# A change to a kernel

A Trainium2 kernel in Tile. Each change is traced through the code before it is run; then its result is given, and at the end why.

## The inputs

From the reference program:

~~~python
D_MODEL = 2048
BATCH = 1
SEQ = 256
DEPTH = 1
DEC_BATCH = 8
DEC_SEQ = 4
PAST_LEN = 1024
PAGE_SIZE = 128
D_FF = 5632
RMS_EPS = 1e-6
RW_HEADS = 16
RW_HEAD_DIM = 64
RW_DIM = RW_HEADS * RW_HEAD_DIM
RW_LORA_W = 64
RW_LORA_A = 64
RW_LORA_G = 128
RW_PROJ = 3 * RW_DIM + RW_LORA_W + RW_LORA_A + RW_LORA_G
RW_LN_EPS = 64e-5
NSA_HEADS = 8
NSA_KV_HEADS = 2
NSA_HPG = NSA_HEADS // NSA_KV_HEADS
NSA_HEAD_DIM = 128
NSA_DIM = NSA_HEADS * NSA_HEAD_DIM
NSA_KV_DIM = NSA_KV_HEADS * NSA_HEAD_DIM
CMP_BLOCK = 32
CMP_HID = 256
SEL_BLOCK = 64
TOP_N = 16
WINDOW = 512
N_BUCKETS = 32
REL_MAX_EXACT = 16
REL_MAX_DIST = 1024
Q_BLOCK = 128
NEG_BIG = -1e30
FORCE_BONUS = 1e4
IN_COLS = RW_PROJ + NSA_DIM + 6 * NSA_KV_DIM + 3 * NSA_HEADS + 2 * D_MODEL
kernel_name = "rwkv7_nsa_parallel_macaron_step"
~~~

The reference program's inputs, by name, type and shape:

~~~text
x_prompt: float32 [1, 256, 2048]
x_sample: float32 [8, 4, 2048]
cache_kv: float32 [1, 80, 128, 4, 2, 128]
cache_win: float32 [1, 8, 512, 2, 2, 128]
state_rwkv: float32 [1, 8, 16, 64, 64]
state_shift: float32 [1, 8, 3328]
page_table: int32 [8, 8]
ffn1_pre_g: float32 [1, 2048]
ffn1_post_g: float32 [1, 2048]
ffn1_w1: float32 [1, 2048, 5632]
ffn1_w3: float32 [1, 2048, 5632]
ffn1_w2: float32 [1, 5632, 2048]
mix_pre_g: float32 [1, 2048]
mix_post_g: float32 [1, 2048]
w_in: float32 [1, 2048, 10008]
rw_mu: float32 [1, 3328]
rw_w0: float32 [1, 1024]
rw_w2: float32 [1, 64, 1024]
rw_a0: float32 [1, 1024]
rw_a2: float32 [1, 64, 1024]
rw_g2: float32 [1, 128, 1024]
rw_k_k: float32 [1, 1024]
rw_k_a: float32 [1, 1024]
rw_r_k: float32 [1, 16, 64]
rw_lnx_w: float32 [1, 1024]
rw_lnx_b: float32 [1, 1024]
cmp_pe: float32 [1, 32, 2, 128]
cmp_w1: float32 [1, 2, 4096, 256]
cmp_w2: float32 [1, 2, 256, 128]
w_br_rw: float32 [1, 1024, 2048]
w_br_nsa: float32 [1, 1024, 2048]
w_out: float32 [1, 2048, 2048]
ffn2_pre_g: float32 [1, 2048]
ffn2_post_g: float32 [1, 2048]
ffn2_w1: float32 [1, 2048, 5632]
ffn2_w3: float32 [1, 2048, 5632]
ffn2_w2: float32 [1, 5632, 2048]
rel_bias: float32 [32, 8]
~~~

## The kernel

This version passes the check below. Parts that the changes do not touch are left out, as marked.

~~~python
from contextlib import ExitStack
import numpy as np
import concourse.bass as bass
import concourse.tile as tile
from concourse import mybir
F32 = mybir.dt.float32
F32R = mybir.dt.float32r
I32 = mybir.dt.int32
AF = mybir.ActivationFunctionType
OP = mybir.AluOpType
AX = mybir.AxisListType
PSUM = bass.MemoryType.PSUM
DRAM = bass.MemoryType.DRAM
D = 2048
KT = 16
NP = 256
NS = 32
NT = NP + NS
NB = 8
FF_PARTS = (16, 16, 12)
DECAY_SCALE = 0.5 * float(np.exp(-0.5))
NEG = -1e30
EPS = 1e-6
LN_EPS = 64e-5
QSCALE = 128 ** -0.5
CH = 9
VEC = {}
# ... lines 28 to 32 left out
NVEC = _c
BUCKET_LO = list(range(16)) + [16, 21, 27, 35, 46, 59, 77, 99, 128, 166, 216, 280, 363, 470, 609, 790]
class Ctx:
    pass
def setup(tc, ctx, a):
    nc = tc.nc
    K = Ctx()
    K.tc, K.nc, K.a, K.ctx = tc, nc, a, ctx
    K.queue, K.rate, K.credit = [], 1.0, 0.0
    K.ticks, K.hold = 0, 0
    K.gang = Gang(K)
    K.ahead = lambda: tc.high_priority(offset=4000)
    K.cst = ctx.enter_context(tc.tile_pool(name="cst", bufs=1))
    K.ps = ctx.enter_context(tc.tile_pool(name="ps", bufs=1, space=PSUM))
    K.xnp = ctx.enter_context(tc.tile_pool(name="xnp", bufs=1))
    K.st = ctx.enter_context(tc.tile_pool(name="st", bufs=1))
    K.vec = K.cst.tile([128, NVEC], F32, name="vec")
    nc.sync.dma_start(K.vec, a["vec"])
    K.cg = K.cst.tile([128, CG_W], F32, name="cg")
    K.ident = K.cg[:, 0:128]
    K.mean = K.cg[:, 128:256]
    K.eps = K.cst.tile([128, 2], F32, name="eps")
    nc.vector.memset(K.eps[:, 0:1], EPS)
    nc.vector.memset(K.eps[:, 1:2], LN_EPS)
    K.xhi = K.xnp.tile([128, KT, NT], F32R, name="xhi")
    K.xlo = K.xnp.tile([128, KT, NT], F32R, name="xlo")
    return K
CG_W = 256
def granule(K, src, w=256, n=4):
    nc = K.nc
    raw = K.st.tile([128, 4, 256], F32, name="raw", bufs=3)[:, :n, :w]
    K.last_dma = nc.sync.dma_start(raw, src)
    for q in range(0, n, 2):
        r = raw[:, q:q + 2]
        hi = K.st.tile([128, 2, 256], F32R, name="whi", bufs=4)[:, :, :w]
        nc.scalar.copy(hi, r)
        lo = K.st.tile([128, 2, 256], F32R, name="wlo", bufs=4)[:, :, :w]
        nc.vector.tensor_sub(lo, r, hi.bitcast(F32))
        for k in range(2):
            yield q + k, hi[:, k], lo[:, k]
# ... lines 73 to 86 left out
def force(K):
    r = step(K)
    if r is None:
        K.ticks = K.hold
    return r is not False
def order(K, ins, first):
    K.tc.add_manual_dep(ins, first.name, mybir.DependencyInfo(mybir.DependencyClass.NoSync, mybir.DependencyReason.DATA),
                        reason="order")
class Gang:
    def __init__(self, K):
        self.K, self.on = K, False
        self.block, self.pos = None, 0
        self.ins, self.wrote, self.readers = [], {}, {}
        self.slots, self.dense, self.inside = {}, None, False
    @staticmethod
    def spans(x):
        ap = getattr(x, "bass_ap", None)
        if ap is None:
            return None
        steps = [(int(s), int(n)) for s, n in ap.ap]
        width, rows = int(np.prod(ap.tensor.shape[1:])), steps[0][1]
        base = int(ap.offset)
        part, off = base // width, base % width
        cols = np.array([off])
        for s, n in steps[1:]:
            cols = (cols[:, None] + s * np.arange(n)[None]).ravel()
        return ap.tensor.name, width, slice(part // 32, (part + rows + 31) // 32), cols
    def local(self, x):
        ap = getattr(x, "bass_ap", None)
        return ap is not None and getattr(ap.tensor, "_space", DRAM) != DRAM
# ... lines 117 to 155 left out
    def close(self):
# ... lines 157 to 162 left out
        for at, need in found:
# ... lines 164 to 169 left out
            for v in sorted(need - have):
                self.K.tc.add_manual_dep(self.ins[first][0], self.ins[v][0].name,
# ... lines 172 to 174 left out
def follow(K, ins, first):
    K.tc.add_manual_dep(ins.ins, first.ins.name,
                        mybir.DependencyInfo(mybir.DependencyClass.NoSync, mybir.DependencyReason.DATA), reason="order")
def tick(K):
    K.ticks += 1
    K.credit = min(K.credit + K.rate, max(K.rate, 2.0))
    while K.credit >= 1:
        K.credit -= 1
        if not step(K):
            K.credit = 0.0
def drain(K, left=0):
    while len(K.queue) > left and force(K):
        pass
def chain(*gens):
    for g in gens:
        yield from g
# ... lines 191 to 207 left out
def dense_multi(K, specs, xhi, xlo, nm=2, before=None):
    nc = K.nc
    w = 128 * nm
    accs = [[K.ps.tile([128, 512], F32, name="acc", bufs=4)[:, :NT] for _ in range(nm)] for _ in specs]
    n = len(specs[0])
    for gi in range(n):
# ... lines 214 to 227 left out
def dense(K, grans, xhi, xlo, nm=2):
    return dense_multi(K, [grans], xhi, xlo, nm)[0]
def split_scaled(K, x, hi, lo, g):
    nc = K.nc
    a = nc.scalar.activation(hi, x, AF.Copy, scale=g)
    nc.vector.scalar_tensor_tensor(lo, x, g, hi.bitcast(F32), op0=OP.mult, op1=OP.subtract)
    return a
def split(K, x, hi, lo):
    nc = K.nc
    nc.scalar.copy(hi, x)
    nc.vector.tensor_sub(lo, x, hi.bitcast(F32))
class SumSq:
    def __init__(self, K, pool):
        self.K, self.pool = K, pool
        self.acc, self.last = None, []
    def add(self, x, last=False):
        nc = self.K.nc
        if self.acc is None:
            self.acc = self.pool.tile([128, NT], F32, name="ssacc", bufs=2)
            return nc.scalar.square(self.acc, x)
        sq = self.pool.tile([128, NT], F32, name="sq", bufs=3)
        ins = nc.scalar.square(sq, x)
        if last:
            self.last.append(sq)
        else:
            nc.gpsimd.tensor_tensor(self.acc, self.acc, sq, op=OP.add)
        return ins
    def rstd(self, out, copy=True):
        K = self.K
# ... lines 257 to 259 left out
        for i, t in enumerate(parts):
            for q in range(4):
                nc.tensor.matmul(p[32 * q:32 * q + 32], K.mean[:, 0:32], t[:, 72 * q:72 * q + 72], start=i == 0,
                                 stop=i == len(parts) - 1, tile_position=(0, 32 * q))
        s = self.pool.tile([128, 72], F32, name="std", bufs=1)
        nc.scalar.activation(s, p, AF.Sqrt, bias=K.eps[:, 0:1])
        nc.vector.reciprocal(s, s)
        r = pst(K, "pv")[:, :NT]
        for q in range(4):
            nc.tensor.matmul(r[:, 72 * q:72 * q + 72], K.ident[:, 32 * q:32 * q + 1].to_broadcast([128, 128]), s,
                             start=True, stop=True)
# ... lines 271 to 273 left out
def sqrt_table(K, ss):
    d = ss.pool.tile([128, 1], F32, name="sqrt0", bufs=1)
    K.nc.scalar.activation(d, ss.acc[:, 0:1], AF.Sqrt)
def enter(K, x, pre, pool, rstd, load=None, upd=None):
    ss = SumSq(K, pool)
    g = K.vec[:, VEC[pre]]
    for gi in range(4):
        if load is not None:
            for kt in (4 * gi, 4 * gi + 2):
                K.nc.sync.dma_start(x[:, kt:kt + 2], load[:, kt:kt + 2])
            if gi == 2:
                K.nc.sync.dma_start(K.cg, K.a["cg"])
        for kt in range(4 * gi, 4 * gi + 4):
            if upd is not None:
                upd(kt)
            last = split_scaled(K, x[:, kt], K.xhi[:, kt], K.xlo[:, kt], g[:, kt:kt + 1])
            if kt < 8:
                done = last
        if gi == 3:
            for kt in range(KT):
                sq = ss.add(x[:, kt], kt >= KT - 2)
                if load is not None:
                    follow(K, sq, done)
            ss.rstd(rstd)
        yield
def post_norm(K, x, u, ss, pool):
    nc = K.nc
    rp = pool.tile([128, NT], F32, name="rpost", bufs=1)
    rps = ss.rstd(rp, copy=False)
    def mul(eng, s, r):
        return eng.tensor_tensor(u[:, s], u[:, s], r[:, None, :].to_broadcast([128, s.stop - s.start, NT]), op=OP.mult)
    def add(eng, s):
        return eng.tensor_tensor(x[:, s], x[:, s], u[:, s], op=OP.add)
    return mul, add, rp, rps
def updater(K, x, u, ss, pool):
    nc = K.nc
    mul, add, rp, rps = post_norm(K, x, u, ss, pool)
    last = []
    def upd(kt):
        if kt < 4:
            m = mul(nc.vector, slice(kt, kt + 1), rp if kt else rps)
            if kt:
                follow(K, m, last[-1])
            else:
                nc.scalar.copy(rp, rps)
            last.append(add(nc.vector, slice(kt, kt + 1)))
        elif kt % 2 == 0:
            s = slice(kt, kt + 2)
            mul(nc.gpsimd, s, rp)
            add(nc.vector, s)
# ... lines 324 to 328 left out
    def pair(eng, s, r, queue):
        m = mul(eng, s, r)
        if eng in last:
            follow(K, m, last[eng])
        elif r is rps:
            nc.scalar.copy(rp, rps)
        last[eng] = add(eng, s)
        queue.dma_start(y[:, s], x[:, s])
# ... lines 337 to 342 left out
def first_pair(K, w1, b1, w3, b3, before):
    return dense_multi(K, [[w1[b1, g] for g in range(4)], [w3[b3, g] for g in range(4)]], K.xhi, K.xlo, before=before)
def ffn(K, first, w1, w3, w2, post, pool, rstd):
    tc, nc = K.tc, K.nc
    f = pool.tile([128, KT, NT], F32, name="f")
    hhi = pool.tile([128, 16, NT], F32R, name="hhi")
    hlo = pool.tile([128, 16, NT], F32R, name="hlo")
    gh = pool.tile([128, KT], F32, name="gh", bufs=1)
    nc.scalar.mul(gh, K.vec[:, VEC[post]], 0.5)
    ss = SumSq(K, pool)
    def up(a1, blk):
        us = []
        for m in range(2):
            t = pool.tile([128, NT], F32, name="ut", bufs=3)
            nc.vector.tensor_tensor(t, a1[m], rstd, op=OP.mult)
            nc.scalar.activation(t, t, AF.Silu)
            nc.gpsimd.tensor_tensor(t, t, rstd, op=OP.mult)
            us.append(t)
        return us
    t0 = 0
    for part, nt in enumerate(FF_PARTS):
        for b in range(nt // 2):
# ... lines 365 to 373 left out
            for m in range(2):
                h = pool.tile([128, NT], F32, name="uh", bufs=2)
# ... lines 376 to 394 left out
CR_W = 616
def cr_const():
# ... lines 397 to 403 left out
    for i, w in ((0, np.ones((32, 32), np.float32)), (1, seq)):
# ... lines 405 to 409 left out
        c[:, 288 + 64 * i:352 + 64 * i] = np.tile(blk, (2, 1))
    for b in range(NB):
        own = (s // 4 == b).astype(np.float32)
        c[:, 416 + b] = np.tile(own, 4)
# ... lines 414 to 418 left out
def shift_evac(K, M, acc, ti, pool):
    nc = K.nc
    P = pool.tile([128, 297], F32, name="P", bufs=4)
    nc.gpsimd.memset(P[:, 0:1], 0.0)
    nc.gpsimd.tensor_copy(P[:, 257:297:5], M.shin[:, ti, :])
    nc.vector.tensor_tensor(P[:, 1:257], acc[:, :NP], M.rstd[:, :NP], op=OP.mult)
    ps = P[:, 257:297].rearrange("p (b t) -> p b t", t=5)[:, :, 1:5]
    nc.vector.tensor_tensor(ps, acc[:, NP:].rearrange("p (b t) -> p b t", t=4),
                            M.rstd[:, NP:].rearrange("p (b t) -> p b t", t=4), op=OP.mult)
    nc.gpsimd.tensor_copy(M.shout[:, ti, :], P[:, 256:297:5])
    return P
def shift_mix(K, M, P, ti, out, pool):
    nc = K.nc
    d = pool.tile([128, 296], F32, name="d", bufs=2)
    nc.gpsimd.tensor_tensor(d, P[:, 0:296], P[:, 1:297], op=OP.subtract)
    mu = K.vec[:, VEC["mu"]][:, ti:ti + 1]
    nc.vector.scalar_tensor_tensor(out[:, :NP], d[:, :NP], mu, P[:, 1:257], op0=OP.mult, op1=OP.add)
    ps = P[:, 257:297].rearrange("p (b t) -> p b t", t=5)[:, :, 1:5]
    ds = d[:, NP:].rearrange("p (b t) -> p b t", t=5)[:, :, 1:5]
    nc.vector.scalar_tensor_tensor(out[:, NP:].rearrange("p (b t) -> p b t", t=4), ds, mu, ps,
                                   op0=OP.mult, op1=OP.add)
def rwkv_prep(K, M, pool):
    nc, a = K.nc, K.a
    vec = lambda n: K.vec[:, VEC[n]]
    cr = pool.tile([128, CR_W], F32, name="cr")
    nc.gpsimd.dma_start(cr, a["cr"])
    M.shin = pool.tile([128, 26, 8], F32, name="shin")
    nc.gpsimd.dma_start(M.shin, a["shin"])
    M.shout = pool.tile([128, 26, 9], F32, name="shout")
    wl = [pool.tile([128, 1024], F32R, name="lw%d" % e) for e in range(2)]
# ... lines 449 to 452 left out
    H = [slice(0, 64), slice(64, 128)]
    for e in range(2):
        nc.scalar.copy(wl[e][H[e]], lr[0][H[e]])
        nc.scalar.copy(wl[e][H[1 - e]], lr[1][H[1 - e]])
        nc.vector.tensor_sub(wl[e][H[1 - e]], lr[1][H[1 - e]], wl[e][H[1 - e]].bitcast(F32))
    lx = [pool.tile([128, NT], F32R, name="lx%d" % e) for e in range(2)]
    ll = pool.tile([128, NT], F32R, name="ll")
    half = pool.tile([128, 4, 8], F32, name="half")
# ... lines 461 to 464 left out
    l24 = pool.tile([128, NT], F32, name="l24")
    c9 = lambda t: t.rearrange("p (c t) -> p c t", t=32)
    V = Ctx()
    def t288(name, bufs=1):
        return pool.tile([128, NT], F32, name=name, bufs=bufs)
    vts = [pool.tile([128, 10, 64], F32, name="v%d" % i) for i in range(2)]
    for v in vts:
        nc.gpsimd.memset(v[:, :, 32:64], 0.0)
    def transposes(src, dst):
# ... lines 474 to 476 left out
        for j in range(4):
            with K.ahead():
                K.nc.tensor.transpose(p0[:, 128 * j:128 * j + 128], flat[:, 128 * j:128 * j + 128], K.ident)
        with K.ahead():
            K.nc.tensor.transpose(p1, src[:, 8], K.ident)
        p4 = p0.rearrange("p (j e d) -> p j e d", j=4, e=2)
        for e in range(2):
            for q in range(2):
                eng = nc.scalar.copy if q == e else nc.vector.tensor_copy
                eng(dst[64 * e:64 * e + 64, q:8:2], p4[64 * q:64 * q + 64, :, e])
            nc.scalar.copy(dst[64 * e:64 * e + 64, 8], p1[:, 64 * e:64 * e + 64])
    def gen_lora(P):
        shift_mix(K, M, P[0], 24, l24, pool)
        nc.scalar.activation(l24[0:64], l24[0:64], AF.Tanh)
        for e in range(2):
            for d in range(2):
                nc.scalar.copy(lx[e][H[d]], l24[H[e]])
            nc.vector.tensor_sub(ll[H[e]], l24[H[e]], lx[e][H[e]].bitcast(F32))
        x25 = t288("x25")
        shift_mix(K, M, P[1], 25, x25, pool)
        nc.scalar.activation(x25, x25, AF.Tanh, scale=0.5)
        nc.vector.tensor_scalar(M.sg, x25, 0.5, 0.5, op0=OP.mult, op1=OP.add)
        yield
    def gen_k(j, P):
        V.ks, V.kxs, V.avs, V.pxs, V.kbs = [], [], [], [], []
        sqs = []
        for i in range(2):
# ... lines 504 to 509 left out
            nc.scalar.activation(sq, k, AF.Square, scale=vec("k_k")[:, hp:hp + 1])
            V.ks.append(k), V.kxs.append(kx), sqs.append(sq)
        yield
        pas, V.lws = [], []
        for i in range(2):
            hp = 2 * j + i
            pa = pst(K, "sc")[:, :NT]
            pz = pst(K, "pv" if i else "tp")[:, :NT]
            ws = slice(hp * 128, hp * 128 + 128)
            for e, p in ((1, pa), (0, pz)):
                with K.ahead():
                    K.nc.tensor.matmul(p, wl[e][:, ws], lx[e], start=True, stop=False)
                with K.ahead():
                    K.nc.tensor.matmul(p, wl[e][H[e], ws], ll[H[e]], start=False, stop=True)
            pas.append((pa, pz))
        for i in range(2):
            hp = 2 * j + i
# ... lines 527 to 534 left out
            nc.gpsimd.tensor_tensor(V.ks[i], V.ks[i], m, op=OP.mult)
            V.avs.append(av), V.lws.append(lw)
        yield
        ssp = pst(K, "pv")[:, :72]
        for i in range(2):
            for q in range(4):
                with K.ahead():
                    K.nc.tensor.matmul(ssp[32 * q:32 * q + 32], cr[:, 552 + 32 * i:584 + 32 * i],
                                     sqs[i][:, 72 * q:72 * q + 72], start=i == 0, stop=i == 1, tile_position=(0, 32 * q))
        inv = pool.tile([128, 72], F32, name="inv")
        nc.vector.tensor_scalar(inv, ssp, 1e-24, None, op0=OP.max)
        nc.scalar.activation(inv, inv, AF.Sqrt)
        nc.vector.reciprocal(inv, inv)
        yield
        for i in range(2):
            hp = 2 * j + i
            pb = pst(K, "tp")[:, :NT]
            for q in range(4):
                for e in range(2):
                    sel = K.ident[:, 32 * q + 2 * i + e:32 * q + 2 * i + e + 1].to_broadcast([128, 64])
                    with K.ahead():
                        K.nc.tensor.matmul(pb[64 * e:64 * e + 64, 72 * q:72 * q + 72], sel, inv, start=True, stop=True,
                                         tile_position=(0, 64 * e))
            lw = V.lws[i]
            kk, av, k = V.kxs[i], V.avs[i], V.ks[i]
            nc.vector.tensor_tensor(kk, kk, pb, op=OP.mult)
            nc.gpsimd.tensor_tensor(av, kk, av, op=OP.mult)
            cs = t288("cs")
            nc.vector.tensor_tensor_scan(cs, cr[:, 0:288], lw, 0.0, op0=OP.mult, op1=OP.add)
            nc.gpsimd.tensor_tensor(lw, cs, lw, op=OP.subtract)
            px = t288("px", 2)
            nc.scalar.activation(px, cs, AF.Exp)
            nc.scalar.activation(cs, cs, AF.Exp, scale=-1.0)
            nc.scalar.activation(lw, lw, AF.Exp)
            nc.vector.tensor_tensor(M.KR[:, hp, :, 32:64], c9(lw), c9(kk), op=OP.mult)
            kb = pool.tile([128, CH, 64], F32, name="kb", bufs=2)
            nc.vector.tensor_tensor(kb[:, :, 0:32], c9(cs), c9(k), op=OP.mult)
            nc.gpsimd.tensor_tensor(kb[:, :, 32:64], c9(cs), c9(av), op=OP.mult)
            nc.gpsimd.tensor_copy(M.PC[:, hp, 0:8], px[:, 31:256:32])
            nc.gpsimd.tensor_copy(M.PC[:, hp, 8:16], px[:, 259:288:4])
            V.pxs.append(px), V.kbs.append(kb)
            yield
    def gen_r(j, P):
        rks = []
        for i in range(2):
# ... lines 580 to 584 left out
            nc.vector.scalar_tensor_tensor(rk, r, vec("r_k")[:, hp:hp + 1], V.ks[i], op0=OP.mult, op1=OP.mult)
            rks.append(rk)
        yield
        for i in range(2):
            hp = 2 * j + i
            kb = V.kbs[i]
            pb = pst(K, "tp")[:, :NT]
            with K.ahead():
                K.nc.tensor.matmul(pb, cr[:, 424:552], rks[i], start=True, stop=True)
            nc.scalar.copy(M.bv[:, hp], pb)
            p0 = K.ps.tile([128, 8, 64], F32, name="sc", bufs=2)
            p1 = pst(K, "pv")[:, :64]
            for c in range(CH):
                for e in range(2):
                    s = slice(64 * e, 64 * e + 64)
                    with K.ahead():
                        K.nc.tensor.matmul(p0[s, c] if c < 8 else p1[s], kb[s, c], M.KR[s, hp, c], start=True, stop=True)
# ... lines 602 to 613 left out
    def gen_kbt(j):
        for i in range(2):
            hp = 2 * j + i
            transposes(V.kbs[i], M.KBT[:, hp])
            yield
    def gen_v(j, P):
        for i in range(2):
            hp = 2 * j + i
            v = t288("vn", 2)
            shift_mix(K, M, P[i], 16 + hp, v, pool)
            nc.gpsimd.tensor_tensor(M.bv[:, hp], M.bv[:, hp], v, op=OP.mult)
            nc.gpsimd.tensor_scalar(M.bv[:, hp], M.bv[:, hp], vec("lnx_b")[:, hp:hp + 1], None, op0=OP.add)
            nc.scalar.copy(vts[i][:, 0:9, 0:32], c9(v))
        yield
        for i in range(2):
            transposes(vts[i], M.UV[:, 2 * j + i])
            yield
    def proj(blk):
        acc = dense(K, [a["w_in"][blk, g] for g in range(4)], K.xhi, K.xlo)
        drain(K, 1)
        return acc
    def evac(acc, t0):
        return [shift_evac(K, M, acc[i], t0 + i, pool) for i in range(2)]
    acc, first = M.first
    K.rate = 2.0
# ... lines 639 to 644 left out
def rwkv_solve(K, M):
    tc, nc = K.tc, K.nc
    with tc.tile_pool(name="slv", bufs=1, side="right", reuse_waits="tile") as sp:
        nt = sp.tile([128, 32, 32], F32, name="nt")
        nc.gpsimd.dma_start(nt, M.nd.rearrange("e p c s t -> (e p c) s t"))
        xt = sp.tile([128, 32, 32], F32, name="xt")
        pr = sp.tile([128, 32, 32], F32, name="pr")
# ... lines 652 to 669 left out
def rwkv_core(K, M):
    tc, nc, a = K.tc, K.nc, K.a
    HS = [slice(0, 64), slice(64, 128)]
    LO = [slice(0, 32), slice(64, 96)]
    UP = [slice(32, 64), slice(96, 128)]
    def heads():
        for hp in range(8):
            for e in range(2):
                yield hp, e, slice(hp * 64, hp * 64 + 64)
    def av(m1, c, stop):
        for hp, e, cs in heads():
            with K.ahead():
                K.nc.tensor.matmul(m1[HS[e], cs], M.TT(LO[e], hp, c), M.UV[LO[e], hp, c, :], start=hp == 0, stop=stop,
                                 skip_group_check=True)
    def yout(m1, c, pool, m0=None):
# ... lines 685 to 696 left out
        mean = pool.tile([128, 8], F32, name="mean", bufs=2)
# ... lines 698 to 700 left out
        sq = pool.tile([128, 8, 64], F32, name="km", bufs=2)
        nc.scalar.square(sq, yv)
        nc.vector.tensor_reduce(M.var[:, c, :], sq, axis=AX.X, op=OP.add)
    def inv_std(c0, c1):
        v = M.var[:, c0:c1]
        nc.scalar.activation(v, v, AF.Sqrt, bias=K.eps[:, 1:2], scale=1.0 / 64)
        nc.vector.reciprocal(v, v)
    def scaled(c, eng):
        yv = M.UV[:, :, c, :]
        eng.tensor_tensor(yv, yv, M.var[:, c, :, None].to_broadcast([128, 8, 64]), op=OP.mult)
    finish = rwkv_gate(K, M, inv_std, scaled)
    with tc.tile_pool(name="rc", bufs=1, side="right", reuse_waits="tile") as pool:
        S = None
        s0 = [M.TA[:, :, hp, :] for hp in range(8)]
        def load_state(hp):
            follow(K, nc.sync.dma_start(s0[hp], a["state"][hp]), K.last_dma)
        m1 = pst(K, "sc")
        av(m1, 0, True)
        for c in range(8):
            if c:
# ... lines 721 to 724 left out
                SP = pool.tile([128, 8, 64], F32, name="SP", bufs=1)
                nc.gpsimd.tensor_tensor(SP, S, M.PC[:, :, c:c + 1].to_broadcast([128, 8, 64]), op=OP.mult)
            m1s = pool.tile([128, 512], F32, name="m1s", bufs=1)
# ... lines 728 to 743 left out
            Sn = pool.tile([128, 8, 64], F32, name="S", bufs=1)
# ... lines 745 to 749 left out
            S = Sn
# ... lines 751 to 758 left out
        m0 = pool.tile([128, 8, 64], F32, name="SP", bufs=1)
        for hp in range(8):
# ... lines 761 to 768 left out
            km = pool.tile([128, 8, 64], F32, name="km", bufs=2)
# ... lines 770 to 773 left out
        m1s = pool.tile([128, 512], F32, name="m1s", bufs=1)
# ... lines 775 to 788 left out
        W = M.KR.rearrange("p a c t -> p (a c t)")
        g2 = W[:, 0:1024]
        follow(K, nc.sync.dma_start(g2, a["rw_g2"]), K.last_dma)
        U8 = pool.tile([128, 8, 64], F32, name="S", bufs=1)
# ... lines 793 to 795 left out
        def states():
            for hp in range(8):
                sv = s0[hp]
                um = pool.tile([128, 8, 64], F32, name="km", bufs=2)
# ... lines 800 to 841 left out
CN = {}
# ... lines 843 to 847 left out
CN_W = _c
CN_B = CN["exch"].start
CN_A = CN["sel4"].start
OH_W = 1572
def bucket_rows(dist):
    d = np.maximum(np.asarray(dist), 0)
    b = np.searchsorted(np.array(BUCKET_LO), d, side="right") - 1
    return (b[None] == np.arange(32).reshape((32,) + (1,) * d.ndim)).astype(np.float32)
# ... lines 856 to 858 left out
    row = np.arange(128)
# ... lines 860 to 886 left out
def oh_sample():
    o = np.zeros((4, 32, OH_W), np.float32)
    for t in range(4):
        pos = 1024 + t
        d = np.concatenate([pos - np.arange(1024), pos - 512 - np.arange(512), pos - 31 - 32 * np.arange(32),
                            t - np.arange(4)])
        o[t] = bucket_rows(d)
    return o.reshape(128, OH_W)
def oh_prompt():
    m = np.arange(384)
    o = np.zeros((128, 384 + 512), np.float32)
    o[:32, :384] = bucket_rows(255 - m) * (m <= 255)
    q = np.arange(128)
    d = (np.arange(2) * 128)[:, None, None] + q[None, None, :] - (32 * np.arange(8) + 31)[None, :, None]
    o[:, 384:] = bucket_rows(d).reshape(32, 4, 4, 128).transpose(2, 0, 1, 3).reshape(128, 512)
    return o
def pst(K, name):
    return K.ps.tile([128, 512], F32, name=name, bufs=2 if name == "sc" else 1)
def cn(M, n):
    c = CN[n]
    return M.cnb[:, c] if c.stop <= CN_B else M.cna[:, c.start - CN_B:c.stop - CN_B]
def tables(K, M):
    tc, nc, a = K.tc, K.nc, K.a
    M.plp = tc.tile_pool(name="pl", bufs=1, side="left", reuse_waits="tile")
    pl = M.plp.__enter__()
    M.tlp = tc.tile_pool(name="tl", bufs=1, side="left", reuse_waits="tile")
    tl = M.tlp.__enter__()
    def load(dst, src):
        nc.gpsimd.dma_start(dst, src)
    M.cna = tl.tile([128, CN_A - CN_B], F32, name="cna")
    load(M.cna, a["cn"][:, CN_B:CN_A])
    M.cnb = pl.tile([128, CN_B], F32, name="cnb")
    load(M.cnb, a["cn"][:, 0:CN_B])
    rb = tl.tile([128, 8], F32, name="rb")
    rb2 = M.rb2 = tl.tile([128, 32], F32, name="rb2")
# ... lines 922 to 926 left out
    M.ohp = tl.tile([128, 384 + 512], F32, name="ohp")
    load(M.ohp, a["oh_p"])
    M.oh = tl.tile([128, OH_W], F32, name="oh")
    load(M.oh, a["oh_s"])
    M.pt = pl.tile([1, 64], I32, name="pt")
    load(M.pt, a["page_table"])
    yield 2
    bw = M.bw = tl.tile([128, 128], F32, name="bw")
# ... lines 935 to 943 left out
    tab = tl.tile([8, 384], F32, name="tab")
# ... lines 945 to 948 left out
def nsa_setup(K, M, pool, pa):
    tc, nc, a = K.tc, K.nc, K.a
    M.kct = pool.tile([128, 512], F32, name="kct")
    nc.gpsimd.dma_start(M.kct, M.kcd)
    M.vc = pool.tile([128, 4, 128], F32, name="vc")
    nc.gpsimd.dma_start(M.vc, M.vcd)
    M.hist, M.hist2 = [], []
    M.yn = pool.tile([128, 8, NT], F32, name="yn")
    M.gt = pool.tile([128, 2, 24], F32, name="gt")
    M.vt = pa.tile([128, 2, 4, 128], F32, name="vt")
    M.vn = pool.tile([32, 4, 128], F32, name="vn")
    M.gw = pool.tile([128, 4, 3], F32, name="gw")
    M.bc = pool.tile([128, 2, 8, 8], F32, name="bc")
    M.cs = pool.tile([128, 2, 8, 8], F32, name="cs")
    M.cst = pool.tile([128, 2, 3, 8], F32, name="cst")
    M.cmul = pool.tile([128, 16], F32, name="cmul")
    nc.gpsimd.tensor_copy(M.cmul, cn(M, "cmul"))
    M.SB = pool.tile([128, OH_W], F32, name="SB")
    M.NB = pool.tile([128, 4, 32], F32, name="NB")
    with tc.tile_pool(name="ns", bufs=1, side="right", reuse_waits="tile") as sp:
        gs = sp.tile([32, 24], F32, name="gs")
        bw, oh = M.bw, M.oh
        for i, (t0, n) in enumerate(((0, 128), (128, 128), (256, 32))):
# ... lines 972 to 976 left out
            for v in range(4):
                with K.ahead():
                    K.nc.tensor.transpose(p[:n, v * 128:v * 128 + 128], M.kv[:, (6, 7, 10, 11)[v], t0:t0 + n], K.ident)
            nc.scalar.copy(M.vt[:, i] if i < 2 else M.vn, p[:n].rearrange("p (v d) -> p v d", d=128))
        yield
        p = pst(K, "tp")
# ... lines 983 to 986 left out
        ge = sp.tile([128, 4, 3, 8], F32, name="ge")
        p3 = p[:, :96].rearrange("p (a h) -> p a h", h=8)
        nc.vector.tensor_tensor(ge.rearrange("p k r h -> p (k r) h"), p3,
                                cn(M, "hmask")[:, None, :].to_broadcast([128, 12, 8]), op=OP.mult)
        nc.vector.tensor_reduce(M.gw.rearrange("p k r -> p (k r)"), ge.rearrange("p k r h -> p (k r) h"), axis=AX.X,
                                op=OP.add)
# ... lines 993 to 1001 left out
        nc.vector.tensor_tensor(M.NB.rearrange("p k (b t) -> p (k b) t", t=4),
                                cn(M, "newmask").rearrange("p (k t) -> p k t", t=4),
                                M.SB[:, None, 1568:1572].to_broadcast([128, 32, 4]), op=OP.add)
        yield
def compress_new(K, M):
    tc, nc, a = K.tc, K.nc, K.a
    with tc.tile_pool(name="cp", bufs=1, side="left", reuse_waits="tile") as sp:
        pe = sp.tile([128, 2, 32], F32, name="pe")
        nc.gpsimd.dma_start(pe, a["cmp_pe"])
        cw2 = sp.tile([128, 2, 2, 128], F32, name="cw2")
        nc.gpsimd.dma_start(cw2, a["cmp_w2"])
        sel4 = sp.tile([128, 32], F32, name="sel4")
        nc.gpsimd.dma_start(sel4, a["cn"][:, CN["sel4"]])
        px = sp.tile([128, 528], F32, name="px")
        nc.gpsimd.memset(px[:, 512:528], 0.0)
        part = sp.tile([128, 256], F32, name="part")
        for k in range(2):
            for g in range(2):
                nc.gpsimd.tensor_tensor(px[:, 256 * g:256 * g + 256].rearrange("p (n l) -> p n l", l=32),
                                        M.kv[:, 2 * k + g, 0:256].rearrange("p (n l) -> p n l", l=32),
                                        pe[:, k, :][:, None, :].to_broadcast([128, 8, 32]), op=OP.add)
            for gi in range(8):
                raw = sp.tile([128, 4, 256], F32, name="craw", bufs=2)
                nc.gpsimd.dma_start(raw, a["cmp_w1"][k, gi])
                yield
                p = pst(K, "tp")[:, :256]
                for q in range(4):
                    with K.ahead():
                        K.nc.tensor.matmul(p[32 * q:32 * q + 32], px[:, gi * 4 + q:gi * 4 + q + 497:16], raw[:, q], start=True, stop=True,
                                         tile_position=(0, 32 * q))
                if gi:
                    nc.vector.tensor_tensor(part, p, part, op=OP.add)
                else:
                    nc.vector.tensor_copy(part, p)
            yield
            hid = sp.tile([128, 2, 16], F32, name="hid")
# ... lines 1038 to 1043 left out
            if k == 0:
# ... lines 1045 to 1048 left out
                nc.vector.tensor_copy(M.kcp[:, :, 0:8], pk.rearrange("p (g n) -> p g n", n=8))
            else:
                for g in range(2):
                    pk = pst(K, "tp")[0:8, :128]
# ... lines 1053 to 1056 left out
        yield
def page_loads(K, pt, dst, src, p0, hist, lag=6, pool=False):
    tc, nc = K.tc, K.nc
    n = dst.shape[1]
    eng, kind = (nc.gpsimd, mybir.EngineType.Pool) if pool else (nc.sync, mybir.EngineType.SP)
    ins, vals = nc.values_load_multi_w_load_instructions(pt[0:1, p0:p0 + n], engines=[kind], min_val=0,
                                                         max_val=src.shape[0] - 1)
    for q in ins:
        if not pool:
            follow(K, q, K.last_dma)
        if len(hist) >= lag:
            follow(K, q, hist[-lag])
    for i in range(n):
        hist.append(eng.dma_start(dst[:, i], src[bass.ds(vals[i], 1)].rearrange("a p f -> (a p) f")))
def compress_cache(K, M, sp):
    tc, nc, a = K.tc, K.nc, K.a
    pt = sp.tile([1, 64], I32, name="pt0")
    follow(K, nc.sync.dma_start(pt, a["page_table"]), K.last_dma)
    ppe = sp.tile([128, 2, 32], F32, name="pe0")
    follow(K, nc.sync.dma_start(ppe, a["cmp_pe"]), K.last_dma)
    cw2 = sp.tile([128, 2, 2, 128], F32, name="cw20")
    follow(K, nc.sync.dma_start(cw2, a["cmp_w2"]), K.last_dma)
    hist = []
    v8 = lambda t: t.rearrange("p (a b) -> p a b", b=8)
    for k in range(2):
        for s in range(2):
            raw = sp.tile([128, 32, 256], F32, name="craw", bufs=1)
# ... lines 1084 to 1088 left out
            for gi in range(8):
                for q, hi, lo in granule(K, a["cmp_w1"][k, gi]):
                    l = gi * 4 + q
                    pe = ppe[:, k, l:l + 1]
                    xh = sp.tile([128, 256], F32R, name="cxh", bufs=3)
                    xl = sp.tile([128, 256], F32R, name="cxl", bufs=3)
# ... lines 1095 to 1106 left out
            hid = sp.tile([128, 2, 256], F32, name="chid", bufs=1)
            if k == 0:
# ... lines 1109 to 1112 left out
                kc = sp.tile([128, 256], F32, name="kc", bufs=1)
                nc.vector.tensor_copy(kc, pk)
                nc.gpsimd.dma_start(M.kcd[:, 256 * s:256 * s + 256], kc)
            else:
# ... lines 1117 to 1122 left out
                for pk4 in range(2):
# ... lines 1124 to 1128 left out
                    vc = sp.tile([128, 128], F32, name="kc", bufs=1)
# ... lines 1130 to 1132 left out
def attn_prompt(K, M, pool):
    tc, nc, a = K.tc, K.nc, K.a
    bias = pool.tile([128, 8, 256], F32, name="bias")
    with tc.tile_pool(name="pa0", bufs=1, side="right", reuse_waits="tile") as sp:
        rb, oh = M.rb2, M.ohp
        hk = sp.tile([128, 8, 256], F32, name="hk")
# ... lines 1139 to 1156 left out
    M.biased = True
    units = [(qt, g, br) for qt in range(2) for g in range(2) for br in range(2)]
    def scores(qt, g, br):
# ... lines 1160 to 1162 left out
        s = pool.tile([128, 4, 256], F32, name="ps", bufs=2)[:, :, :nk]
        st = pool.tile([128, 3, 4], F32, name="pst", bufs=2)
# ... lines 1165 to 1183 left out
    for i, (qt, g, br) in enumerate(units):
# ... lines 1185 to 1188 left out
        for kt in range(qt + 1):
# ... lines 1190 to 1193 left out
            pt = pool.tile([128, 512], F32, name="ppt", bufs=2)
# ... lines 1195 to 1203 left out
def attn_prompt_cmp(K, M):
# ... lines 1205 to 1217 left out
    pt = pst(K, "tp")
# ... lines 1219 to 1221 left out
    pt = pt.rearrange("p (h g q n) -> p q g h n", h=4, g=2, q=2)
    for qt in range(2):
        s = M.cs[:, qt]
        st = M.cst[:, qt]
        b8 = lambda t: t[:, :, None].to_broadcast([128, 8, 8])
        nc.vector.tensor_tensor(s.rearrange("p (g h) n -> p g h n", g=2), pt[:, qt, :, :, 0:8],
                                M.bc[:, qt].rearrange("p (g h) n -> p g h n", g=2), op=OP.add)
        nc.vector.tensor_reduce(st[:, 0], s, axis=AX.X, op=OP.max)
        nc.vector.tensor_tensor(s, s, b8(st[:, 0]), op=OP.subtract)
        nc.scalar.activation(s, s, AF.Exp)
        nc.vector.tensor_tensor(s, s, M.cmul[:, 8 * qt:8 * qt + 8][:, None, :].to_broadcast([128, 8, 8]),
                                op=OP.mult)
        nc.vector.tensor_reduce(st[:, 1], s, axis=AX.X, op=OP.add)
# ... lines 1235 to 1237 left out
        nc.vector.tensor_tensor(s, s, b8(st[:, 2]), op=OP.mult)
        ss.append(s)
        yield
    for qt in range(2):
        pcts = []
        for g in range(2):
            p = pst(K, "tp")
            for h in range(4):
                with K.ahead():
                    K.nc.tensor.transpose(p[0:8, 128 * h:128 * h + 128], ss[qt][:, 4 * g + h], K.ident)
            pct = spare[0:8, 512 * g:512 * g + 512] if qt else spare[0:8, 1728 + 1152 * g:2240 + 1152 * g]
            nc.scalar.copy(pct, p[0:8])
            pcts.append(pct)
        yield
        for g in range(2):
# ... lines 1253 to 1258 left out
def sample_loads_k(K, M, pk, L):
    a = K.a
    L.k = []
    for i in range(2):
        b = 2 * pk + i
        for hf in range(2):
            kt = M.sl.tile([128, 4, 256], F32, name="ksel", bufs=4)
            for q in range(0, 4, 2):
                page_loads(K, M.pt, kt[:, q:q + 2], a["cache_sel"][:, 0], 8 * b + 4 * hf + q, M.hist)
                yield
            L.k.append(kt)
def sample_loads_w(K, M, pk, L):
    a = K.a
    L.wk = []
    for i in range(2):
        L.wk.append(M.q.rearrange("p a t -> p (a t)")[:, 1024 * i:1024 * i + 1024].rearrange("p (g k) -> p g k", g=2))
        follow(K, K.nc.sync.dma_start(L.wk[i], a["win_k"][2 * pk + i]), K.last_dma)
        yield
def sample_loads_v(K, M, pk, L):
    a = K.a
    L.v = []
    for i in range(2):
        b = 2 * pk + i
        for hf in range(2):
            vt = M.sl.tile([128, 4, 256], F32, name="vsel", bufs=4)
            page_loads(K, M.pt, vt, a["cache_sel"][:, 1], 8 * b + 4 * hf, M.hist2, pool=True)
            L.v.append(vt)
            yield
U32 = [slice(32 * u, 32 * u + 32) for u in range(4)]
def sample_dot(K, L, p, c0, n, rhs):
    for u in range(4):
        with K.ahead():
            K.nc.tensor.matmul(p[U32[u], c0:c0 + n], L.qp[:, u], rhs(u), start=True, stop=True, tile_position=(0, 32 * u))
def sample_max(K, L, s, r):
    nc = K.nc
    nc.vector.tensor_reduce(L.st[:, 0, r:r + 1], s, axis=AX.X, op=OP.max)
    nc.vector.tensor_scalar(L.st[:, 0, r:r + 1], L.st[:, 0, r:r + 1], -1.0, None, op0=OP.mult)
    nc.scalar.activation(s, s, AF.Exp, bias=L.st[:, 0, r:r + 1], accum_out=L.st[:, 1, r:r + 1])
def sample_inv(K, M, L, pk, r):
    nc = K.nc
    nc.vector.tensor_scalar(L.st[:, 1, r:r + 1], L.st[:, 1, r:r + 1], 1e-30, None, op0=OP.max)
    nc.vector.reciprocal(L.st[:, 1, r:r + 1], L.st[:, 1, r:r + 1])
    nc.vector.tensor_tensor(L.st[:, 2, r:r + 1], L.st[:, 1, r:r + 1], M.gw[:, pk, r:r + 1], op=OP.mult)
def sample_query(K, M, pool, pk, L):
    nc = K.nc
    L.qp = pool.tile([128, 4, 32], F32, name="qp", bufs=4)
    nc.gpsimd.memset(L.qp, 0.0)
    for u in range(4):
        b, g = 2 * pk + u // 2, u % 2
        nc.gpsimd.tensor_copy(L.qp[:, u, 0:16].rearrange("p (h t) -> p h t", t=4),
                              M.q[:, 4 * g:4 * g + 4, 256 + 4 * b:260 + 4 * b])
def sample_select(K, M, pool, pk, L):
    nc = K.nc
    L.st = pool.tile([128, 3, 3], F32, name="sst", bufs=3)
    L.e = pool.tile([128, 32], F32, name="ecmp", bufs=3)
# ... lines 1314 to 1320 left out
    im = pool.tile([128, 64], F32, name="im", bufs=2)
# ... lines 1322 to 1327 left out
    mn = pool.tile([128, 2], F32, name="mn", bufs=2)
    L.dr = dr = pool.tile([128, 14], F32, name="dr", bufs=3)
# ... lines 1330 to 1334 left out
def sample_scores(K, M, pool, pk, L):
    nc, wks = K.nc, L.wk
    S = pool.tile([128, 1600], F32, name="S", bufs=2)
# ... lines 1338 to 1344 left out
    for hf in range(2):
# ... lines 1346 to 1356 left out
    pcx = pool.tile([128, 4, 32], F32, name="pcx", bufs=2)
# ... lines 1358 to 1361 left out
    L.S, L.pcx = S, pcx
    yield 2
def sample_out(K, M, pool, pk, L):
    nc, a = K.nc, K.a
    U = U32
    S, st, pcx, wvs = L.S, L.st, L.pcx, []
    for i in range(2):
        wvs.append(pool.tile([128, 4, 256], F32, name="wv", bufs=2))
        nc.gpsimd.dma_start(wvs[i], a["win_v"][2 * pk + i].rearrange("(p j) f -> p j f", j=4))
    px = pool.tile([128, 384], F32, name="pxt", bufs=2)
# ... lines 1372 to 1381 left out
    def tr(src):
        p = pst(K, "sc")
        for j in range(4):
            with K.ahead():
                K.nc.tensor.transpose(p[:, 128 * j:128 * j + 128], src(j), K.ident)
        pt = pool.tile([128, 4, 128], F32, name="spt", bufs=2)
        nc.scalar.copy(pt, p.rearrange("p (j r) -> p j r", j=4))
        return pt
    def pv(br, pt, rhs):
        for j in range(4):
            for u in range(4):
                with K.ahead():
                    K.nc.tensor.matmul(po[U[u], 128 * br:128 * br + 128], pt[:, j, U[u]], rhs(u, j),
                                     start=False, stop=False, skip_group_check=True, tile_position=(0, 32 * u))
# ... lines 1396 to 1413 left out
    o = pool.tile([128, 128], F32, name="o", bufs=2)
# ... lines 1415 to 1428 left out
def window_out(K, M):
    nc, a = K.nc, K.a
    for b in range(NB):
        follow(K, nc.gpsimd.dma_start(M.o["winK"][b, :, :, 0:508], a["win_k"][b, :, :, 4:512]), K.last_dma)
        yield
        follow(K, nc.gpsimd.dma_start(M.o["winV"][b, 0:508], a["win_v"][b, 4:512]), K.last_dma)
        yield
def side_work(K, M, rp):
    tc, nc = K.tc, K.nc
    pool = lambda name: tc.tile_pool(name=name, bufs=1, side="right", reuse_waits="tile")
    M.biased = False
    core = rwkv_core(K, M)
    def scan():
        K.rate = 2.0
        yield from rwkv_solve(K, M)
        K.rate = 2.0
        for mark in core:
            if mark == "tail":
                break
            yield
    yield from interleave(K, scan(), chain(compress_new(K, M), tables(K, M)))
    K.rate = 2.5
    def prompt():
        yield from core
        rp.__exit__(None, None, None)
        M.np = pool("np")
        np_ = M.np.__enter__()
        M.pa = pool("pa")
        pa = M.pa_ = M.pa.__enter__()
        yield from nsa_setup(K, M, np_, pa)
        yield from attn_prompt(K, M, pa)
    L = [Ctx() for _ in range(4)]
    M.sl = None
    sl = M.slp = tc.tile_pool(name="sl", bufs=1, side="left", reuse_waits="tile")
    def first():
        while not M.biased:
            yield 1
        M.sl = sl.__enter__()
        yield from sample_loads_k(K, M, 0, L[0])
        yield from sample_loads_v(K, M, 0, L[0])
    yield from interleave(K, prompt(), first())
    M.pa.__exit__(None, None, None)
    K.rate = 4.0
    with pool("sa") as sa:
        for pk in range(4):
# ... lines 1474 to 1478 left out
        for pk in range(4):
# ... lines 1480 to 1487 left out
def gate(K, M, blk):
    nc, a = K.nc, K.a
    acc = dense(K, [a["w_in"][blk, g] for g in range(4)], K.xhi, K.xlo)
    g = M.nq.tile([128, 2, NT], F32, name="gev", tag="g", bufs=3)
    for m in range(2):
        nc.vector.tensor_tensor(g[:, m], acc[m], M.rstd, op=OP.mult)
    nc.scalar.activation(g, g, AF.Tanh, scale=0.5)
    nc.gpsimd.tensor_scalar(g, g, 0.5, 0.5, op0=OP.mult, op1=OP.add)
    return g
class Parts:
    def __init__(self, K, M):
        self.K, self.M, self.t = K, M, {}
        self.hi, self.lo = Part(self, 0), Part(self, 1)
    def get(self, kt):
        if kt not in self.t:
            hi, lo = (self.M.sl.tile([128, NT], F32R, name=n, bufs=4) for n in ("yhi", "ylo"))
            split(self.K, self.M.bv[:, kt], hi, lo)
            self.t[kt] = hi, lo
        return self.t[kt]
class Part:
    def __init__(self, parts, i):
        self.parts, self.i = parts, i
    def __getitem__(self, at):
        return self.parts.get(at[1])[self.i]
def branch(K, w, j, g, hi, lo):
    acc = dense(K, [K.a[w][j, i] for i in range(2)], hi, lo)
    for m in range(2):
        K.nc.vector.tensor_tensor(g[:, m], acc[m], g[:, m], op=OP.mult)
def mixer(K, M):
    tc, nc, a = K.tc, K.nc, K.a
    pool = lambda name, side="right": tc.tile_pool(name=name, bufs=1, side=side, reuse_waits="tile")
    rp_cm = pool("rp")
    rp = rp_cm.__enter__()
    M.cr = rp.tile([128, 8], F32, name="crb")
    nc.gpsimd.dma_start(M.cr, a["cr"][:, 416:424])
    M.KR = rp.tile([128, 8, CH, 64], F32, name="KR")
    TA = rp.tile([128, 8, 8, 64], F32, name="TT")
    TB = rp.tile([128, 8, 64], F32, name="TB")
    M.TA, M.TB = TA, TB
    M.TT = lambda r, hp, c, cols=slice(0, 64): TA[r, hp, c, cols] if c < 8 else TB[r, hp, cols]
    M.KBT = rp.tile([128, 8, CH, 64], F32, name="KBT")
    M.UV = rp.tile([128, 8, CH, 64], F32, name="UV")
    M.PC = rp.tile([128, 8, 16], F32, name="PC")
    M.var = rp.tile([128, CH, 8], F32, name="var")
    def proj(blk):
        return dense(K, [a["w_in"][blk, g] for g in range(4)], K.xhi, K.xlo)
# ... lines 1534 to 1538 left out
    with pool("nq", "left") as M.nq:
        M.q = M.nq.tile([128, 8, NT], F32, name="q")
        M.kv = M.nq.tile([128, 12, NT], F32, name="kv")
        M.ng = M.nq.tile([24, NT], F32, name="ng")
        M.kcp = M.nq.tile([128, 2, 32], F32, name="kcp")
        nc.gpsimd.memset(M.kcp, 0.0)
        M.vcp = M.nq.tile([8, 2, 128], F32, name="vcp")
# ... lines 1546 to 1557 left out
        nc.scalar.activation(M.ng, M.ng, AF.Tanh, scale=0.5)
        nc.vector.tensor_scalar(M.ng, M.ng, 0.5, 0.5, op0=OP.mult, op1=OP.add)
# ... lines 1560 to 1579 left out
        M.mg = pool("mg")
        mg = M.mg.__enter__()
        M.ghi = mg.tile([128, KT, NT], F32R, name="ghi")
        M.glo = mg.tile([128, KT, NT], F32R, name="glo")
        for j in range(8):
            g = M.nq.tile([128, 2, NT], F32, name="gld", tag="g", bufs=3)
            nc.sync.dma_start(g, M.sg_nsa[j])
            r = M.nq.tile([128, 2, NT], F32, name="mld", tag="g", bufs=3)
# ... lines 1588 to 1591 left out
def body(tc, a, o):
    nc = tc.nc
    with ExitStack() as ctx:
        K = setup(tc, ctx, a)
        M = Ctx()
        M.o = o
        pool = lambda name, side="left": tc.tile_pool(name=name, bufs=1, side=side, reuse_waits="tile")
        dr = ctx.enter_context(tc.tile_pool(name="dr", bufs=1, space=DRAM))
        M.nd = dr.tile([2, 8, 8, 32, 32], F32, name="nd")
        M.xd = dr.tile([128, 32, 32], F32, name="xd")
        M.td = dr.tile([8, 384], F32, name="td")
        M.kcd = dr.tile([128, 512], F32, name="kcd")
        M.vcd = dr.tile([128, 4, 128], F32, name="vcd")
        M.sg_nsa = dr.tile([8, 128, 2, NT], F32, name="sgnsa")
        M.mrg = dr.tile([8, 128, 2, NT], F32, name="mrg")
        xs = dr.tile([128, KT, NT], F32, name="xs")
        M.rstd = K.cst.tile([128, NT], F32, name="rstdm")
        with pool("x1") as xp, pool("cc", "right") as cc, pool("fp") as fp:
            x = xp.tile([128, KT, NT], F32, name="x")
            rstd = fp.tile([128, NT], F32, name="rstd")
# ... lines 1612 to 1620 left out
        with pool("mid") as M.mid:
            M.bv = M.mid.tile([128, 8, NT], F32, name="bv")
            M.sg = M.mid.tile([128, NT], F32, name="sg")
# ... lines 1624 to 1626 left out
        with pool("x2") as xp:
            x = xp.tile([128, KT, NT], F32, name="x")
            rstd = xp.tile([128, NT], F32, name="rstd2")
            for q in range(4):
                nc.sync.dma_start(x[:, 4 * q:4 * q + 4], xs[:, 4 * q:4 * q + 4])
            with pool("fo") as fo:
                f = fo.tile([128, KT, NT], F32, name="f")
# ... lines 1634 to 1651 left out
def blocks(w, nb=256):
    k, n = w.shape
    return np.ascontiguousarray(w.reshape(k // 512, 4, 128, n // nb, nb).transpose(3, 0, 2, 1, 4))
def feat(v):
    return np.asarray(v).reshape(-1, 128).T
def cg_const():
    c = np.zeros((128, CG_W), np.float32)
    c[:, 0:128] = np.eye(128)
    c[:, 128:256] = 1.0 / D
    return c
# ... lines 1662 to 1705 left out
OUTS = {
# ... lines 1707 to 1714 left out
def kernel(**inputs):
# ... lines 1716 to 1719 left out
    for name, v in lay_out(inputs).items():
        arrays[f"in_{name}_dram"] = v
        a[name] = nc.dram_tensor(f"in_{name}_dram", v.shape, mybir.dt.from_np(v.dtype), kind="ExternalInput").ap()
    for name, shape in OUTS.items():
        o[name] = nc.dram_tensor(f"out_{name}_dram", shape, F32, kind="ExternalOutput").ap()
# ... lines 1725 to 1732 left out
    sp = r["rwkv_p"].reshape(2, 64, 8, 64).transpose(2, 0, 3, 1).reshape(16, 64, 64)
# ... lines 1734 to 1740 left out
~~~

## The check

Each version is built for the chip and then run in the instruction-level simulator with its race detector on. The run must end, and the outputs must be finite and agree with the reference within bounds. A version can fail by a data race, a semaphore race, a deadlock, NaN or inf, wrong values, a read of memory that it has not written, or a refusal by the build. The simulator fills memory that was never written with NaN and refuses most reads of bytes that still belong to an earlier tile. Tile gives a tile its slot at its first write; tiles of one tag take their slots in the order in which the code first writes them, while other ready work may be reordered; a deadlock over slots is found when the kernel is built. The race detector takes semaphore waits and drains, with what follows from them, as order. Queue order serves between TensorE's matmuls and transposes, except in the row-tile case below; on another engine it does not order a compute instruction's write after an earlier compute instruction's read, whatever the distance. It also counts as data races, when nothing orders them, two engines on one PSUM bank and 32-partition quadrant, reads included; two matmuls from different row tiles of one tiling mode into one bank and quadrant; and two Pool instructions in which different Q7 cores both read or both write the same 16 partitions, the cores being counted from each operand's start partition. A wait on an engine's compute instruction covers its earlier compute instructions. Most reads of SBUF or PSUM bytes last written under another tensor's name are refused, padding included.

## Change 1, to the kernel above

~~~diff
--- before.py
+++ after.py
@@ -266,8 +266,9 @@
         nc.vector.reciprocal(s, s)
         r = pst(K, "pv")[:, :NT]
         for q in range(4):
-            nc.tensor.matmul(r[:, 72 * q:72 * q + 72], K.ident[:, 32 * q:32 * q + 1].to_broadcast([128, 128]), s,
-                             start=True, stop=True)
+            rows = slice(32 * q, 32 * q + 32)
+            nc.tensor.matmul(r[:, 72 * q:72 * q + 72], K.ident[rows, 32 * q:32 * q + 1].to_broadcast([32, 128]), s[rows],
+                             start=True, stop=True, tile_position=(32 * q, 0))
         if copy:
             nc.scalar.copy(out, r)
         return r
@@ -456,7 +457,9 @@
         nc.scalar.copy(wl[e][H[1 - e]], lr[1][H[1 - e]])
         nc.vector.tensor_sub(wl[e][H[1 - e]], lr[1][H[1 - e]], wl[e][H[1 - e]].bitcast(F32))
     lx = [pool.tile([128, NT], F32R, name="lx%d" % e) for e in range(2)]
-    ll = pool.tile([128, NT], F32R, name="ll")
+    ll = [pool.tile([128, NT], F32R, name="ll%d" % e) for e in range(2)]
+    for e in range(2):
+        nc.vector.memset(ll[e].bitcast(F32), 0.0)
     half = pool.tile([128, 4, 8], F32, name="half")
     nc.vector.tensor_scalar(half[:, 0], vec("w0"), 0.5, None, op0=OP.mult)
     nc.vector.tensor_scalar(half[:, 1], vec("a0"), 0.5, None, op0=OP.mult)
@@ -491,7 +494,7 @@
         for e in range(2):
             for d in range(2):
                 nc.scalar.copy(lx[e][H[d]], l24[H[e]])
-            nc.vector.tensor_sub(ll[H[e]], l24[H[e]], lx[e][H[e]].bitcast(F32))
+            nc.vector.tensor_sub(ll[e][H[e]], l24[H[e]], lx[e][H[e]].bitcast(F32))
         x25 = t288("x25")
         shift_mix(K, M, P[1], 25, x25, pool)
         nc.scalar.activation(x25, x25, AF.Tanh, scale=0.5)
@@ -520,7 +523,7 @@
                 with K.ahead():
                     K.nc.tensor.matmul(p, wl[e][:, ws], lx[e], start=True, stop=False)
                 with K.ahead():
-                    K.nc.tensor.matmul(p, wl[e][H[e], ws], ll[H[e]], start=False, stop=True)
+                    K.nc.tensor.matmul(p, wl[e][:, ws], ll[e], start=False, stop=True)
             pas.append((pa, pz))
         for i in range(2):
             hp = 2 * j + i
@@ -551,10 +554,11 @@
             pb = pst(K, "tp")[:, :NT]
             for q in range(4):
                 for e in range(2):
-                    sel = K.ident[:, 32 * q + 2 * i + e:32 * q + 2 * i + e + 1].to_broadcast([128, 64])
+                    rows = slice(32 * q, 32 * q + 32)
+                    sel = K.ident[rows, 32 * q + 2 * i + e:32 * q + 2 * i + e + 1].to_broadcast([32, 64])
                     with K.ahead():
-                        K.nc.tensor.matmul(pb[64 * e:64 * e + 64, 72 * q:72 * q + 72], sel, inv, start=True, stop=True,
-                                         tile_position=(0, 64 * e))
+                        K.nc.tensor.matmul(pb[64 * e:64 * e + 64, 72 * q:72 * q + 72], sel, inv[rows], start=True,
+                                           stop=True, tile_position=(32 * q, 64 * e))
             lw = V.lws[i]
             kk, av, k = V.kxs[i], V.avs[i], V.ks[i]
             nc.vector.tensor_tensor(kk, kk, pb, op=OP.mult)
@@ -1020,15 +1024,19 @@
                 nc.gpsimd.tensor_tensor(px[:, 256 * g:256 * g + 256].rearrange("p (n l) -> p n l", l=32),
                                         M.kv[:, 2 * k + g, 0:256].rearrange("p (n l) -> p n l", l=32),
                                         pe[:, k, :][:, None, :].to_broadcast([128, 8, 32]), op=OP.add)
-            for gi in range(8):
-                raw = sp.tile([128, 4, 256], F32, name="craw", bufs=2)
-                nc.gpsimd.dma_start(raw, a["cmp_w1"][k, gi])
-                yield
+            for gi in range(0, 8, 2):
+                raws = []
+                for h in range(2):
+                    raws.append(sp.tile([128, 4, 256], F32, name="craw", bufs=2))
+                    nc.gpsimd.dma_start(raws[h], a["cmp_w1"][k, gi + h])
+                yield 2
                 p = pst(K, "tp")[:, :256]
-                for q in range(4):
-                    with K.ahead():
-                        K.nc.tensor.matmul(p[32 * q:32 * q + 32], px[:, gi * 4 + q:gi * 4 + q + 497:16], raw[:, q], start=True, stop=True,
-                                         tile_position=(0, 32 * q))
+                for h in range(2):
+                    for q in range(4):
+                        l = 4 * (gi + h) + q
+                        with K.ahead():
+                            K.nc.tensor.matmul(p[32 * q:32 * q + 32], px[:, l:l + 497:16], raws[h][:, q], start=h == 0,
+                                               stop=h == 1, tile_position=(0, 32 * q))
                 if gi:
                     nc.vector.tensor_tensor(part, p, part, op=OP.add)
                 else:
~~~

### Trace

1. The diff, hunk by hunk.
- Hunk A (`SumSq.rstd`): the four broadcast matmuls into `r = pst(K, "pv")[:, :NT]` change from K=128 to K=32, with operands `K.ident[rows, ...]` and `s[rows]` and `tile_position=(32 * q, 0)`.
- Hunk B (`rwkv_prep`): `ll` becomes two F32R tiles `ll0`, `ll1` of [128, 288], each zeroed by a VectorE memset through `bitcast(F32)`.
- Hunk C (`gen_lora`): `tensor_sub` writes `ll[e][H[e]]`.
- Hunk D (`gen_k`): the second LoRA matmul uses the full `wl[e][:, ws]` and `ll[e]`, K=128, into `pa` ("sc") and `pz` ("pv" or "tp").
- Hunk E (`gen_k`): the selector matmuls into `pb = pst(K, "tp")[:, :NT]` become K=32 with `inv[rows]` and `tile_position=(32 * q, 64 * e)`.
- Hunk F (`compress_new`): `gi` steps by 2, two "craw" tiles (bufs=2) per trip, `yield 2`, and eight matmuls accumulate over `h` into `p` ("tp").

2. Hunk A, values and legality. Before the change, `out[m, n] = sum_k ident[k, 32q] * s[k, n] = s[32q, n]`. After it, k runs over 32q..32q+31 only, and the single nonzero entry `ident[32q, 32q]` lies in that range, so the value is still `s[32q, n]`. Both operands start at partition 32q, which matches the row position 0, 32, 64, 96. The output starts at partition 0, which matches column 0. The Trainium skill, "TensorE: Matmul & The Clock Gate", asks for exactly this match and reports four K=32 row tiles running concurrently. `s` is written whole by `activation(s, p, AF.Sqrt, ...)` and `reciprocal(s, s)`, so every `s[rows]` has a writer.

3. Hunk A, PSUM addresses. `pst` allocates `[128, 512]` F32, which is 2048 bytes per partition, one bank.
- q=0: row tile 0, partitions 0-127, bytes 0-287.
- q=1: row tile 32, partitions 0-127, bytes 288-575.
- q=2: row tile 64, partitions 0-127, bytes 576-863.
- q=3: row tile 96, partitions 0-127, bytes 864-1151.

All four write the same bank on all four quadrants. The tile shape is 32 rows by 128 columns each time, so this is one tiling mode with four different row tiles.

4. Does anything order these four matmuls? The loop body holds only the matmul, with no drain and no wait written. The column ranges are disjoint, so no byte is written twice. Each matmul waits on `reciprocal(s, s)` and on the load of `K.cg`, and these inputs are the same for all four, so nothing holds q=1 back once q=0 has issued. Tile serializes a same-bank pair on two engines, but two TensorE instructions get queue order only, and it leaves row tiles writing one bank to the kernel author. The check accepts queue order on TensorE except across row tiles. The Trainium skill, "PSUM — Partial Sum Buffer", says different row tiles cannot access one bank at the same time, that software must synchronize them, and that such writes raised the collision error when measured. Before the change all four ran on the full array, where queue order was enough. The q=0 and q=1 matmuls now form the pair that the check counts as a race: different row tiles, one mode, one bank and quadrant, no semaphore between them.

5. When is `rstd` first reached? `enter` calls `ss.rstd(rstd)` at `gi == 3`, and `post_norm` calls `ss.rstd(rp, copy=False)`. The call sites in `body` are left out. The changed lines are unconditional in `rstd`, so every call runs them. `rwkv_prep` consumes `M.rstd` in `shift_evac`, so a call of `rstd` comes before hunks C to E execute.

6. Hunks B and C. Who writes `ll[e]` before its first read? The memset covers all 128 partitions by 288 columns under the tile's own name, and `tensor_sub` then overwrites `ll[0][0:64]` and `ll[1][64:128]`. Both run on VectorE on the same tile, and Tile tracks that write-after-write. The two inputs of the subtraction, `l24[H[e]]` and `lx[e][H[e]]`, start on the same partition, as before. The write through `bitcast(F32)` is a 4-byte SBUF write. Whether the build objects to an F32R matmul operand partly produced by an F32 memset, the Trainium skill does not say; the printed lines show no rule broken, and this stays a small open risk. Space grows by one tile of 288 × 4 = 1152 bytes per partition, and the pool total cannot be formed from the printed lines.

7. Hunk D. For e=0 the sum runs over 128 partitions: rows 0-63 give `wl[0][0:64] · ll[0][0:64]` as before, and rows 64-127 give `wl[0][64:128] · 0`. Is that half of `wl` written and finite? `nc.scalar.copy(wl[e][H[1 - e]], ...)` and the following `tensor_sub` write it, and the first matmul of the group already reads `wl[e][:, ws]`. The extra term is therefore zero. The case e=1 is the mirror image. The flags `start=True` then `start=False` form one group per bank, with both matmuls now on the full array, so this hunk is sound.

8. Hunk E. The selector column is 32q + 2i + e with 2i + e at most 3, so its one nonzero row lies inside `rows` and the values are unchanged. The writes into the single "tp" bank run as follows.
- (q=0, e=0): row tile 0, partitions 0-63, bytes 0-287.
- (q=0, e=1): row tile 0, partitions 64-127, bytes 0-287.
- (q=1, e=0): row tile 32, partitions 0-63, bytes 288-575.
- (q=3, e=1): row tile 96, partitions 64-127, bytes 864-1151.

The pair (0,0) and (0,1) touches different quadrants. The pair (0,0) and (1,0) comes from different row tiles of the 32×64 mode into quadrants 0 and 1 of one bank. `K.ahead()` only raises priority. This is the fault of step 4 a second time, later in the run.

9. Hunk F. Trip gi=0 takes both "craw" slots, with l = 0..3 for h=0 and l = 4..7 for h=1. Trip gi=2 needs both slots again, and they are released by the gi=0 matmuls, which are written earlier and need neither new tile, so no cycle forms. Trip gi=6, h=1, q=3 gives l = 31 and the slice 31:528:16, which has 32 elements ending at 527, inside `px` [128, 528] and inside the memset 512:528. Each q writes its own quadrant, so `start=True` at h=0 clears only that quadrant's bits, and h=1 adds. All matmuls use row position 0. `if gi` still copies at gi=0 and adds at 2, 4 and 6. No other "tp" tile is written between `pst` and the evacuation, since the yield precedes `pst`. How `yield 2` is consumed is left out (`step`, `interleave`); `tables` yields the same value.

10. Weighing. Hunks B, C, D and F close on printed lines, apart from a small chance of a build refusal over the memset, the space or the K=32 broadcast operand, which would come first if it occurred. Hunks A and E keep the values but put unsynchronized row-tile matmuls into one bank and quadrant, on every schedule. The first met should be the q=0 and q=1 pair in `rstd`, in the "pv" bank, ahead of `pb` in `gen_k`. The version is expected to fail with a data race reported as a PSUM bank conflict.

Verdict before the run: it fails with a data race (chance of passing: 4 in 100).

### Result

The version failed with a data race.

~~~text
PsumBankConflict: PSUM bank conflict (core 0): PE WRITE(pv_407) and the earlier PE WRITE(pv_407) both use PSUM bank 6, partitions 0-31, and nothing orders them: the earlier instruction is PE instruction #170 and engine PE is only synchronized with PE instructions through #157. PSUM collision: two Tensor Engine matmuls from different row tiles (stationary operands at SBUF partitions 0 and 32, tiling mode 32x128) write the same PSUM bank quadrant (partitions 0-127 and 0-127) without ordering. The PE array runs different row tiles of one tiling mode concurrently; on trn2 this is NRT error 1004 (PSUM_COLLISION) at 4 or more fp32 columns per matmul and silently wrong sums at 1-2 columns.
Prior Instruction I-408 :  PE Matmult wait:S[DVE_49]>=35 out=[dt.float32@pv_407_set:[[512, 128], [1, 72]]] in=[dt.float32@std_404_set:[[72, 32], [1, 72]], dt.float32@cg_69_set:[[256, 32], [0, 128]]] start_tensor_calc=True stop_tensor_calc=True tile_size=(32, 128) tile_position=(0, 0) 
Current Instruction I-409 :  PE Matmult out=[dt.float32@pv_407_set+72:[[512, 128], [1, 72]]] in=[dt.float32@std_404_set+2304:[[72, 32], [1, 72]], dt.float32@cg_69_set+8224:[[256, 32], [0, 128]]] start_tensor_calc=True stop_tensor_calc=True tile_size=(32, 128) tile_position=(32, 0) 
~~~

## Trying a fix

Step 4 found this fault: PE instructions I-408 and I-409 are the q=0 and q=1 matmuls of `rstd`, row tiles 0 and 32 of mode 32x128, both writing `pv_407` in bank 6. Step 8 names the same slip in `gen_k`. Each place needs one row tile for its bank.

~~~diff
--- before.py
+++ after.py
@@ -267,7 +267,6 @@
         r = pst(K, "pv")[:, :NT]
         for q in range(4):
-            rows = slice(32 * q, 32 * q + 32)
-            nc.tensor.matmul(r[:, 72 * q:72 * q + 72], K.ident[rows, 32 * q:32 * q + 1].to_broadcast([32, 128]), s[rows],
-                             start=True, stop=True, tile_position=(32 * q, 0))
+            nc.tensor.matmul(r[:, 72 * q:72 * q + 72], K.ident[:, 32 * q:32 * q + 1].to_broadcast([128, 128]), s,
+                             start=True, stop=True)
         if copy:
             nc.scalar.copy(out, r)
@@ -555,9 +554,8 @@
             for q in range(4):
                 for e in range(2):
-                    rows = slice(32 * q, 32 * q + 32)
-                    sel = K.ident[rows, 32 * q + 2 * i + e:32 * q + 2 * i + e + 1].to_broadcast([32, 64])
+                    sel = K.ident[:, 32 * q + 2 * i + e:32 * q + 2 * i + e + 1].to_broadcast([128, 64])
                     with K.ahead():
-                        K.nc.tensor.matmul(pb[64 * e:64 * e + 64, 72 * q:72 * q + 72], sel, inv[rows], start=True,
-                                           stop=True, tile_position=(32 * q, 64 * e))
+                        K.nc.tensor.matmul(pb[64 * e:64 * e + 64, 72 * q:72 * q + 72], sel, inv, start=True, stop=True,
+                                         tile_position=(0, 64 * e))
             lw = V.lws[i]
             kk, av, k = V.kxs[i], V.avs[i], V.ks[i]
~~~

With K=128 every broadcast matmul has row position 0, so queue order serves in both banks, and the one-hot columns give the same values. Four separate banks are not free: `acc`, `sc`, `tp` and `pv` already take all eight. The zeroed `ll` tiles and the paired `craw` loads stay. The failing version was already built, so space and slots should hold; the remaining risk is a hidden fault in the paired accumulation or its `yield 2`. Chance of passing: 92 in 100.

The patched version passed the check.

The run confirms that the restored full-array matmuls end the conflict and that the kept hunks pass together; it was not run on a chip. The patch cures both places and gives up the K=32 row tiles in `rstd` and `gen_k`. "Each place needs one row tile for its bank" is too strong: a semaphore between the row tiles would also order them. The `gen_k` fault was never reported on its own.

## Why change 1 failed

The deciding rule stands in the check and in the Trainium skill, "PSUM — Partial Sum Buffer": different row tiles of one tiling mode must not write one bank and quadrant at once, and software must synchronize them. Disjoint columns do not help. Before the change these matmuls used all 128 rows at row position 0, where queue order suffices.

A chip would be exposed too: that page reports error 1004 from 4 fp32 columns per matmul, and these write 72 (not run).

The trace in hindsight. The verdict before the first run was right. Steps 3 and 4 decided it, and they hold on the point that counts: four row tiles write one bank, with nothing holding q=1 behind q=0. One sentence of step 4 is inexact: it says each matmul waits on `reciprocal(s, s)` and on the load of `K.cg`, but the message shows one wait, `S[DVE_49]>=35`, on the first of the pair only, and the second carries none. Step 5 rested on call sites left out in `body`, and step 9 on the left-out `step` and `interleave` for `yield 2`. The first run reached the simulator, so the build accepted the memset through `bitcast(F32)`, the added 1152 bytes and the K=32 broadcast operands, which settles the doubts of steps 6 and 10. The patched version keeps the `ll`, LoRA and `compress_new` edits and passed, which agrees with steps 6, 7 and 9 in the simulator. The fault of step 8 was not reported, since the run stopped earlier.

To carry over. When a change slices matmul operands by partition and gives them different row values in `tile_position`, list the PSUM bank and quadrants each matmul writes. Two row tiles of one tiling mode in one bank and quadrant need an order between them, such as a semaphore wait, even when their columns are disjoint; otherwise give them separate banks, or keep all the matmuls into the bank on one row tile, as the patch does.
